# A change to a kernel

A Trainium2 kernel in raw Bass. Each change is traced through the code before it is run; then its result is given, and at the end why.

## The inputs

From the reference program:

~~~python
D_MODEL = 1024
BATCH = 1
SEQ = 128
DEPTH = 2
DEC_BATCH = 1
DEC_SEQ = 512
PAST_LEN = 128
GRID_W = 64
N_DIR = 2
N_ADA = 6
RMS_EPS = 1e-6
N_A_LAYERS = (DEPTH + 1) // 2
N_B_LAYERS = DEPTH // 2
A_HEADS = 8
A_DK = D_MODEL // 16
A_DV = D_MODEL // A_HEADS
A_CHUNK = 64
A_QK = A_HEADS * A_DK
A_V = A_HEADS * A_DV
A_COLS = 2 * A_QK + 2 * A_V + 2 * N_DIR * A_HEADS
B_HEAD_DIM = 64
B_HEADS = D_MODEL // B_HEAD_DIM
B_LORA_W = 64
B_LORA_A = 64
B_LORA_G = 128
B_DECAY_SCALE = 0.606531
B_LN_EPS = 64e-5
D_FF = 128 * ((8 * D_MODEL // 3 + 127) // 128)
N_EXPERTS = 8
TOP_K = 2
D_FF_EXPERT = D_FF // 2
kernel_name = 'bidir_mlstm_rwkv7_prefix_diffusion_step'
~~~

The reference program's inputs, by name, type and shape:

~~~text
x_prompt: float32 [1, 128, 1024]
x_sample: float32 [1, 512, 1024]
state_mlstm_C: float32 [1, 1, 2, 8, 64, 128]
state_mlstm_n: float32 [1, 1, 2, 8, 64]
state_mlstm_m: float32 [1, 1, 2, 8]
state_rwkv_S: float32 [1, 1, 2, 16, 64, 64]
c: float32 [1, 1024]
c_ctx: float32 [1024]
w_ada: float32 [2, 1024, 6144]
b_ada: float32 [2, 6144]
g_norm1: float32 [2, 1024]
g_norm2: float32 [2, 1024]
w_m_in: float32 [1, 1024, 3104]
b_m_in: float32 [1, 3104]
g_m_head: float32 [1, 1024]
w_m_out: float32 [1, 1024, 1024]
mu_rwkv: float32 [1, 6, 1024]
w_rkv: float32 [1, 3, 1024, 1024]
w_decay0: float32 [1, 2, 1024]
w_decay1: float32 [1, 2, 1024, 64]
w_decay2: float32 [1, 2, 64, 1024]
w_iclr0: float32 [1, 2, 1024]
w_iclr1: float32 [1, 2, 1024, 64]
w_iclr2: float32 [1, 2, 64, 1024]
w_gate1: float32 [1, 1024, 128]
w_gate2: float32 [1, 128, 1024]
k_k: float32 [1, 1024]
k_a: float32 [1, 1024]
r_k: float32 [1, 16, 64]
g_ln_x: float32 [1, 1024]
b_ln_x: float32 [1, 1024]
w_rwkv_out: float32 [1, 1024, 1024]
w_ff_gu: float32 [1, 1024, 5632]
w_ff_down: float32 [1, 2816, 1024]
w_router: float32 [1, 1024, 8]
b_router: float32 [1, 8]
w_exp_gu: float32 [1, 8, 1024, 2816]
w_exp_down: float32 [1, 8, 1408, 1024]
g_final: float32 [1024]
~~~

## The kernel

This version passes the check below. Parts that the changes do not touch are left out, as marked.

~~~python
from contextlib import ExitStack
import numpy as np
import concourse.bass as bass
from concourse import mybir
F32 = mybir.dt.float32
ALU = mybir.AluOpType
ACT = mybir.ActivationFunctionType
AX = mybir.AxisListType
P = 128
D = 1024
KT = D // P
LAT, CTX = 512, 128
TOK = LAT + CTX
HALVES = ((0, LAT), (LAT, TOK))
NADA = 6
EPS = 1e-6
AH, DK, DV = 8, 64, 128
CH = TOK // P
BH, HD = 16, 64
# ... lines 20 to 24 left out
NE = 8
ET = DFF // 2 // P
IN_TILES = 26
CAP = 192
RING = 3
ADA_SLOTS = 4
IN_SLABS = 13
EARLY = (0, 1, 2, 3, 4, 6, 7, 9, 10)
LATE = (5, 8, 11)
GROUPS = EARLY + LATE
# ... lines 35 to 45 left out
VEC = {}
# ... lines 47 to 55 left out
        self.sem, self.names, self.at = sem, names, {n: k + 1 for k, n in enumerate(names)}
# ... lines 57 to 83 left out
    for n, (c, kind) in enumerate(VK):
# ... lines 85 to 161 left out
def build(nc, A):
    with ExitStack() as ctx:
        def sb(name, shape, dtype=F32):
            return ctx.enter_context(nc.sbuf_tensor(name, shape, dtype))
        def sem(name):
            return ctx.enter_context(nc.semaphore(name))
# ... lines 168 to 173 left out
        mods = sb("mods", [P, 2, NADA, KT, 2])
# ... lines 175 to 177 left out
        rstd = sb("rstd", [P, TOK])
        NA = 34560
        arena = sb("arena", [P, NA])
        PS = ctx.enter_context(nc.psum_tensor("PS", [P, 8, 512], F32))
        psf = PS[:].rearrange("p b n -> p (b n)")
        def cst(name, rows=slice(0, P)):
            a, w = CONST[name]
            return const[rows, a:a + w]
        def vcol(name, k, n=1):
            a, _ = VEC[name]
            if isinstance(k, int):
                return vec[:, a + k:a + k + n]
            return vec[:, bass.ds(k + a, n)]
# ... lines 191 to 229 left out
        gi, gf = z[:, 0], z[:, 1]
# ... lines 231 to 356 left out
        hn2 = r(KT, TOK)
# ... lines 358 to 362 left out
        mx1, mx2, e12, p1, p2 = r(CH), r(CH), r(CH), r(CH), r(CH)
        rows_f, over = r(2, CH), r(1)
# ... lines 365 to 370 left out
        hnt = r(CH, D)
        out2 = r(CH, D)
        xg = r(2, D)
        yo = r(2, D)
        xe = r(KT, CAP)
        hide = r(ET, CAP)
# ... lines 377 to 382 stand in the diff
        slab_ready = [sem(f"slab_ready{k}") for k in range(RING)]
        tiles_done = sem("tiles_done")
# ... lines 385 to 388 left out
        ada_used, ada_copied, ada_t, ada_done = sem("ada_used"), sem("ada_copied"), sem("ada_t"), sem("ada_done")
# ... lines 390 to 394 left out
        BY_VECTOR = (tuple(range(KT)), (1, 3, 5, 7), (), (1, 3, 5, 7))
# ... lines 396 to 403 left out
        def seven_steps(name, dve_names, act_names=("c1",)):
            return tuple(Steps(sem(f"{name}_{e}"), list(n)) for e, n in (("pe", SEVEN), ("act", act_names), ("dve", dve_names), ("sums", SUMS), ("tokens", TOKENS)))
# ... lines 406 to 425 left out
        out_done = sem("out_done")
# ... lines 427 to 432 left out
        exp_in, exp_done = sem("exp_in"), sem("exp_done")
        y_ready = sem("y_ready")
# ... lines 435 to 440 left out
        xg_in, xg_t = sem("xg_in"), sem("xg_t")
        xe_act, xe_dve = sem("xe_act"), sem("xe_dve")
        turn_t, turned_act, turned_dve = sem("turn_t"), sem("turned_act"), sem("turned_dve")
        down_rows = sem("down_rows")
        dense_down = sem("dense_down")
# ... lines 446 to 456 stand in the diff
                                 ("rkv", [2] * 12), ("lora", [2, 1]), ("rout", [2] * 4), ("moe", [2] * 15 * NE)):
            base[name] = after[-1] if after else 0
            for t in slab_tiles:
                after.append((after[-1] if after else 0) + t)
# ... lines 461 to 474 left out
        LO, HI = slice(0, HT), slice(HT, TOK)
# ... lines 476 to 488 left out
        TURN_BANKS = (3, 5, 6)
        def tile_done(eng, name, t):
            eng.wait_ge(tiles_done, t + (base[name] + 1))
        def stream(sp, dram, first, count, width):
# ... lines 493 to 498 left out
            while k < count:
                rest = (count - k) // RING
# ... lines 501 to 523 left out
        def credit(eng, s, n):
            eng.sem_inc(s, n)
# ... lines 526 to 550 left out
        def _(sp):
# ... lines 552 to 566 left out
            sp.dma_start(vec[:], A["vec"]).then_inc(vec_in, 16)
            sp.dma_start(x[:], A["x"]).then_inc(loaded, 16)
            sp.dma_start(const[:, 0:FIRST_CONST], A["const"][:, 0:FIRST_CONST]).then_inc(loaded, 16)
            for s in slab_ready:
                sp.sem_inc(s, 16 * 48 // RING)
# ... lines 572 to 578 left out
            sp.dma_start(const[:, FIRST_CONST:], A["const"][:, FIRST_CONST:]).then_inc(loaded, 16)
# ... lines 580 to 582 left out
            sp.dma_start(wrouter[:], A["wrouter"]).then_inc(wrouter_in, 16)
# ... lines 584 to 593 left out
            sp.dma_start(A["m_out"][0:32], gf[0:32, TOK - 1:TOK], allow_slow_non_contiguous=True).then_inc(out_done, 16)
            sp.dma_start(A["m_out"][32:64], gf[32:64, LAT:LAT + 1], allow_slow_non_contiguous=True).then_inc(out_done, 16)
            mpe.wait(sp, "T14")
            sp.dma_start(Cst[:, :, 0, :], A["C0"]).then_inc(state_loaded, 16)
            in_dve.wait(sp, "C22", IN_SLABS - 1)
            in_act.wait(sp, "c1", IN_SLABS - 1)
            sp.dma_start(x[:], A["x"]).then_inc(x_back, 16)
# ... lines 601 to 604 left out
            sp.dma_start(A["C_out"], Cst[:, :, 1, :]).then_inc(out_done, 16)
            mdve.wait(sp, "hn9")
            late_load(9)
            sp.wait_ge(out_done, 48)
# ... lines 609 to 616 left out
            sp.dma_start(l2_first, A["l2"][0]).then_inc(l2_in, 16)
# ... lines 618 to 620 left out
            def l2_load(j):
                prep_pe.wait(sp, "gate", j - 1)
                sp.dma_start(l2, A["l2"][j]).then_inc(l2_in, 16)
            def rkv_load(j):
                if j > 1:
                    last_dve.wait(sp, "y", j - 2)
                sp.dma_start(rkv[j % 2], A["rkv_s"][j]).then_inc(rkv_in[j % 2], 16)
            def st_load(j):
                if j:
                    chain_pe.wait(sp, "y", j - 1)
                for n, u in enumerate((0, 17)):
                    sp.dma_start(St[:, u], A["S0"][j, :, n]).then_inc(st_in, 16)
            rkv_load(0)
            rkv_load(1)
            for j in range(KT):
# ... lines 636 to 643 left out
                sp.dma_start(A["S_out"][j], So).then_inc(st_out, 16)
                if j + 2 < KT:
                    rkv_load(j + 2)
            sp.wait_ge(st_out, 16 * KT)
            last_dve.wait(sp, "yg", KT - 1)
            sp.dma_start(slots, A["slots"]).then_inc(slots_in, 16)
# ... lines 650 to 655 stand in the diff
                for k in range(per):
                    slot = (n0 + k) % RING
                    sp.wait_ge(tiles_done, e * 30 + after[n0 + k - RING])
# ... lines 659 to 661 left out
                    else:
                        src = A["exd"][bass.ds(e * 4 + (k - ET), 1)].rearrange("a p n -> p (a n)")
                        w = SLAB
# ... lines 665 to 671 stand in the diff
            pool.wait_ge(loaded, 32)
            mpool.done(pool.memset(glow[0:64], 1.0), "ones")
            for d in range(2):
                rows = slice(32 * d, 32 * d + 32)
                heads = cst("ident")[rows, 32 * d:32 * d + AH].unsqueeze(2).to_broadcast([32, AH, 64])
                mpool.wait(pool, "pick0" if d else "ones")
                mpool.done(pool.tensor_copy(pick_pair[rows].rearrange("p (h n) -> p h n", h=AH), heads), f"pick{d}")
# ... lines 679 to 681 left out
            def one_hot_rows(d):
                rows = cst("ident")[bot, 64 + d * 32:64 + d * 32 + AH]
                return pool.tensor_copy(ng[bot, d], rows.unsqueeze(2).to_broadcast([64, AH, P]))
            def spread(n):
                d, c = MGRP[n]
                pick = cst("ident")[0:64, d * 32:d * 32 + AH].unsqueeze(2).to_broadcast([64, AH, P])
# ... lines 688 to 712 left out
            for u in range(NU):
                n, hf = u // 2, u % 2
                if hf and n + 2 < len(MGRP):
                    mpe.wait(pool, f"D{u}")
# ... lines 717 to 736 left out
            for q in range(NE * CAP // (3 * P)):
                pool.dma_start(A["rows"].rearrange("(q p a) n -> q p (a n)", p=P, a=3)[q], zeros).then_inc(zero_stored, 16)
# ... lines 739 to 761 left out
            dense = pool.value_load(rows_i[0:1, 2 * CH:2 * CH + 1], min_val=0, max_val=1)
            with pool.If(1 - dense):
                def rows(k, c):
                    return bass.IndirectOffsetOnAxis(ap=rows_i[:, k * CH + c:k * CH + c + 1].bitcast(mybir.dt.uint32), axis=0)
                for c in range(CH):
# ... lines 767 to 777 stand in the diff
            def norm(n):
                pe.wait_ge(norm_add, 5 * n + 5)
                for a, b in HALVES:
                    pe.matmul(stats[:, a:b], cst("ones"), sq_buf[n][:, 0, a:b], start=True, stop=False)
                pe.wait_ge(norm_sq, 8 * n + 7)
                for a, b in HALVES:
                    pe.matmul(stats[:, a:b], cst("ones"), sq_buf[n][:, 6, a:b], start=False, stop=False)
# ... lines 785 to 790 left out
            pe.sem_inc(tiles_done, 96)
# ... lines 792 to 866 left out
            for k in range(IN_SLABS):
# ... lines 868 to 871 left out
                if g:
                    if g > 2:
                        pe.wait_ge(ada_done, g - 1)
# ... lines 875 to 877 left out
            pe.wait_ge(ada_done, len(EARLY) - 1)
# ... lines 879 to 883 left out
            pe.wait_ge(ada_done, len(EARLY))
# ... lines 885 to 895 left out
            def spread_winter(pair):
                for lo, hi in HALVES:
                    for d in range(2):
                        rows = slice(32 * d, 32 * d + 32)
# ... lines 900 to 902 left out
            for n, (c, kind) in enumerate(VK):
                if n >= 4:
                    (mdve if VK[n - 4][1] == "k" else mact).wait(pe, f"T{n - 4}")
# ... lines 906 to 1075 left out
            def lora_mm(j, which):
                kind, cols, b = "wa".index(which[0]), LO if which[2:] == "lo" else HI, lora_bank(j, which)
# ... lines 1078 to 1356 left out
            def token_major(n):
                if n >= 5:
                    pe.wait_ge(hnt_ready, n - 4)
                c, half = n // 2, n % 2
# ... lines 1361 to 1368 left out
            pe.wait_ge(ada_copied, len(GROUPS))
# ... lines 1370 to 1384 left out
            for i in range(4):
                for t in range(2):
                    kt = 2 * i + t
                    for c in range(CH):
                        m = pe.matmul(PS[:, (1, 2, 6, 7)[i], t * 256:t * 256 + CAP], hnt[:, c, kt * P:(kt + 1) * P], place[:, c],
                                      start=c == 0, stop=c == CH - 1)
                m.then_inc(xg_t, 1)
            n0 = slab_n["pe"]
            pe.wait_ge(ada_done, len(GROUPS))
            pe.wait_ge(routes_ready, 1)
            dense = pe.value_load(rows_i[0:1, 2 * CH:2 * CH + 1], min_val=0, max_val=1)
            with pe.If(dense):
                pe.wait_ge(hnt_ready, 2 * CH)
                pe.wait_ge(comb_ready, 1)
                for e in range(NE):
                    pe.wait_ge(free["cb"], e + 1)
                    for c in range(CH):
                        m = pe.matmul(acc(e % 3)[:, c * P:(c + 1) * P], comb_w[:, c, e:e + 1].to_broadcast([P, P]), cst("ident"),
# ... lines 1403 to 1405 left out
                with pe.Fori(0, NE) as e:
# ... lines 1407 to 1423 left out
                    for h in range(2):
# ... lines 1425 to 1432 left out
                            m = mm_tile(pe, (2 * ET + o) % 3, lambda f: down_part(slots, f, q * P, P), lambda f, lo, hi: hid[:, f, lo:hi], ET)
                            m.then_inc(dense_down, 1)
# ... lines 1435 to 1440 stand in the diff
                        slot = (n0 + k) % RING
                        pe.wait_ge(slab_ready[slot], e * 80 + 16 * ((n0 + k) // RING + 1))
# ... lines 1443 to 1454 left out
                def turn(e):
                    pe.wait_ge(xg_in, e * 48)
                    pe.wait_ge(pair_used, e * ET + (9 - ET))
                    for n, b in enumerate(TURN_BANKS):
                        if n == 1:
                            pe.wait_ge(yo_act, e * 2)
                        if n == 2:
                            pe.wait_ge(yo_dve, e * 2)
# ... lines 1463 to 1466 left out
                def down(e, ahead):
                    at = lambda k: n0 + ET + k
                    for h in range(2):
                        a, b = ROWS_BANK[h], REST_BANK[h]
                        slots = [at(2 * h) % RING, at(2 * h + 1) % RING]
                        rows = lambda f, c0, n: pe.matmul(PS[:, a, c0:c0 + n], hide[:, f, 0:P], down_part(slots, f, c0, n), start=f == 0, stop=f == ET - 1)
                        rest = lambda f, q: pe.matmul(PS[64 * q:64 * q + 64, b, 0:256], hide[:, f, P:CAP], down_part(slots, f, 256 * q, 256), start=f == 0, stop=f == ET - 1)
                        for part in range(2):
                            n = at(2 * h + part)
                            pe.wait_ge(slab_ready[n % RING], e * 80 + (16 * (n // RING + 1) + ahead * 80))
                            if part == 0 and h == 0:
                                pe.wait_ge(yo_act, e * 2 + (2 * ahead + 1))
                                pe.wait_ge(yo_dve, e * 2 + (2 * ahead + 1))
                                pe.wait_ge(pair_used, e * ET + (ahead * ET + 1 + 6))
                            if part == 0 and h == 1:
                                pe.wait_ge(yo_act, e * 2 + (2 * ahead + 2))
                                pe.wait_ge(yo_dve, e * 2 + (2 * ahead + 2))
# ... lines 1484 to 1486 left out
                            if part == 1 and h == 0:
                                pe.wait_ge(pair_used, e * ET + (ahead * ET + 1 + ET))
                            if part:
                                rows(5, 256, 256)
                            for f in (range(0, 5), range(6, ET))[part]:
                                m = rows(f, 0, 512)
                            if part:
                                m.then_inc(down_rows, 1)
                                rest(5, 1)
                            else:
                                rows(5, 0, 256)
                            for f in (range(0, 5), range(6, ET))[part]:
                                rest(f, 0)
                                m = rest(f, 1)
                            if part == 0:
                                m = rest(5, 0)
                            m.then_inc(tiles_done, 2)
                gate_up(0, True)
                with pe.Fori(1, NE) as e:
                    turn(e)
# ... lines 1507 to 1530 stand in the diff
                for kt in range(KT):
                    if done:
                        act.wait_ge(done, at + kt + 1)
                    act.activation(buf[:, kt], x[:, kt], ACT.Square).then_inc(norm_sq, 1)
                norm_root(n)
            def norm_root(n):
                act.wait_ge(norm_sum, n + 1)
                act.activation(rstd[:], stats, ACT.Ln, bias=cst("eps"), scale=1.0 / D).then_inc(norm_ln, 1)
                act.wait_ge(norm_ln, n + 1)
                act.activation(rstd[:], rstd[:], ACT.Exp, scale=-0.5).then_inc(norm_std, 1)
            act.wait_ge(vec_in, 16)
            act.wait_ge(cond_zero, 1)
            act.activation(scond[:, :, 0:2], vcol("cond", 0, 2 * KT).rearrange("p (a b) -> p a b", b=2), ACT.Silu).then_inc(cond_ready, 1)
            act.wait_ge(loaded, 32)
            norm_a(0, hn)
            def copy_rows(group, bank):
# ... lines 1547 to 1549 left out
                act.activation(ada_rows[:, group % 2], PS[:, bank, 0:256], ACT.Copy).then_inc(ada_copied, 1)
            copy_rows(0, 0)
            copy_rows(1, 1)
            def copy_late(group):
                act.wait_ge(ada_used, group + 1)
                act.activation(late_rows[group], late_bank[group], ACT.Copy).then_inc(ada_copied, 1)
            def norm_b(n, buf, layer, which):
                for kt in range(KT):
                    act.wait_ge(norm_x, 8 * n + kt + 1)
                    for s, (lo, hi) in enumerate(HALVES[0:1] if kt in BY_VECTOR[n] else HALVES):
                        act.activation(buf[:, kt, lo:hi], buf[:, kt, lo:hi], ACT.Identity,
                                       bias=mods[:, layer, 3 * which, kt, s:s + 1],
                                       scale=gs[:, layer, which, kt, s:s + 1]).then_inc(norm_done, 2 if kt in BY_VECTOR[n] else 1)
            act.wait_ge(mods_ready, 1)
            norm_b(0, hn, 0, 0)
            R = slice(0, 64)
# ... lines 1566 to 1573 left out
            def row_weights():
# ... lines 1575 to 1581 left out
                for c in range(CH):
                    mact.done(act.activation(ws_r[R, c * P:(c + 1) * P], g_row[R, c * P:(c + 1) * P], ACT.Exp,
                                             bias=gend[R, c:c + 1]), f"ws{c}")
                mact.done(act.activation(dec[R], dec[R], ACT.Exp), "dec")
            b_at = VEC["b_in"][0]
            def finish_in(k):
                for n in (2 * k, 2 * k + 1):
                    in_dve.wait(act, "C22" if n % 2 else "C12", k)
                    if n < 18:
                        act.activation(z[:, n], z[:, n], ACT.Copy, scale=DK ** -0.5).then_inc(in_fin, 1)
# ... lines 1592 to 1608 left out
            for n, (c, kind) in enumerate(VK):
                if kind != "k":
                    mpe.wait(act, f"T{n}")
# ... lines 1612 to 1638 left out
            def residual_laps(n, buf, pe_steps, act_steps, dve_steps, u, tiles):
                for k in range(4):
# ... lines 1641 to 1644 left out
                    for kt in ((2 * k - 2, 2 * k - 1) if k else ()) + ((6, 7) if k == 3 else ()):
                        act.wait_ge(tiles, kt + 1)
                        act.activation(buf[:, kt], x[:, kt], ACT.Square).then_inc(norm_sq, 1)
# ... lines 1648 to 1665 left out
            for p in range(4):
# ... lines 1667 to 1670 left out
                for kt in (2 * p, 2 * p + 1):
                    act.wait_ge(ffd_tiles, kt + 1)
                    act.activation(hn1[:, kt], x[:, kt], ACT.Square).then_inc(norm_sq, 1)
# ... lines 1674 to 1823 left out
            residual_laps(3, hn2, ro_pe, ro_act, ro_dve, rout_u, rout_tiles)
            norm_root(3)
            norm_b(3, hn2, 1, 1)
            copy_late(11)
            for n in range(2 * CH):
                act.wait_ge(hnt_t, n + 1)
                act.activation(hnt[:, n // 2, (n % 2) * 512:(n % 2) * 512 + 512], PS[:, 3 + n % 5, :], ACT.Copy).then_inc(hnt_ready, 1)
            act.wait_ge(exp_in, 1)
            act.activation(e12, e12, ACT.Exp).then_inc(exp_done, 1)
            act.wait_ge(routes_ready, 1)
            dense = act.value_load(rows_i[0:1, 2 * CH:2 * CH + 1], min_val=0, max_val=1)
            with act.If(dense):
                credit(act, free["cb"], 3)
                for e in range(NE):
                    act.wait_ge(cb_full, e + 1)
                    act.activation(cb[:, e], acc(e % 3), ACT.Copy).then_inc(free["cb"], 1)
# ... lines 1840 to 1844 left out
            with act.Else():
# ... lines 1846 to 1849 left out
                def fetch(e):
                    act.dma_start(xg[:, 0], rows_of(e, 0, P)).then_inc(xg_in, 16)
                    for q in range(2):
                        act.dma_start(xg[64 * q:64 * q + 64, 1, 0:512], rows_of(e, P, CAP)[:, q * 512:(q + 1) * 512]).then_inc(xg_in, 16)
                credit(act, yo_act, 2)
                credit(act, yo_stored, 48)
                def expert(e, after):
                    for f in range(ET):
                        tile_done(act, "moe", e * 30 + (2 * f + 1))
                        act.activation(sge[:, f % 4], PS[:, f % 4, 0:CAP], ACT.Silu).then_inc(gate_done, 1)
                    if after:
                        act.wait_ge(turn_t, e * 3 + 1)
                        act.activation(xe[:, 0:4, 0:P], PS[:, TURN_BANKS[0], :].rearrange("p (t n) -> p t n", t=4), ACT.Copy).then_inc(turned_act, 1)
                        act.wait_ge(turn_t, e * 3 + 3)
                        rest = PS[:, TURN_BANKS[2], :].rearrange("p (j q n) -> p q j n", j=4, q=2)
                        act.activation(xe[:, :, P:CAP].rearrange("p (q j) n -> p q j n", q=2), rest, ACT.Copy).then_inc(turned_act, 1)
                    if after > 1:
                        fetch(e + 2)
                    act.wait_ge(yo_stored, e * 48 + 48)
                    for half in range(2):
                        act.wait_ge(down_rows, e * 2 + (half + 1))
                        act.activation(yo[:, 0, half * 512:half * 512 + 512], PS[:, ROWS_BANK[half], :], ACT.Copy).then_inc(yo_act, 1)
                    act.wait_ge(yo_act, e * 2 + 4)
                    act.dma_start(rows_of(e, 0, P), yo[:, 0]).then_inc(yo_stored, 16)
                    act.wait_ge(yo_dve, e * 2 + 4)
                    for q in range(2):
                        act.dma_start(rows_of(e, P, CAP).rearrange("r (h q c) -> r q h c", h=2, q=2)[:, q],
                                      yo[64 * q:64 * q + 64, 1, 0:512].rearrange("p (h c) -> p h c", h=2)).then_inc(yo_stored, 16)
                for i in (0, 2):
                    act.wait_ge(xg_t, i + 1)
                    src = PS[:, (1, 2, 6, 7)[i], :].rearrange("p (t n) -> p t n", t=2)[:, :, 0:CAP]
                    act.activation(xe[:, 2 * i:2 * i + 2], src, ACT.Copy).then_inc(xe_act, 1)
                act.wait_ge(scattered, 16 * 2 * CH)
                fetch(1)
                with act.Fori(0, NE - 2) as e:
                    expert(e, 2)
# ... lines 1886 to 1910 stand in the diff
            def link(ins):
                n_chain[0] += 1
                ins.then_inc(dve_chain, 1)
                dve.wait_ge(dve_chain, n_chain[0])
# ... lines 1915 to 1919 left out
            def context(n, buf, layer, which, kt):
                dve.wait_ge(norm_x, 8 * n + kt + 1)
                dve.tensor_scalar(buf[:, kt, LAT:TOK], buf[:, kt, LAT:TOK], gs[:, layer, which, kt, 1:2],
                                  mods[:, layer, 3 * which, kt, 1:2], ALU.mult, ALU.add).then_inc(norm_ctx, 1)
            def norm_v(n, buf, which=None):
                dve.wait_ge(norm_std, n + 1)
                for kt in range(KT):
                    dve.tensor_tensor(buf[:, kt], x[:, kt], rstd[:], ALU.mult).then_inc(norm_x, 1)
# ... lines 1928 to 1970 left out
            def other_blocks(k, out1, out2, u, pe_steps, dve_steps, bias=None):
# ... lines 1972 to 1978 left out
                dve.sem_inc(tiles_done, 2)
# ... lines 1980 to 1993 left out
            def residual_pair(k, layer, kind, u, n0, count, pe_steps, act_steps, dve_steps, sums, tiles, n, buf):
# ... lines 1995 to 2021 left out
                dve.sem_inc(tiles, 1)
# ... lines 2023 to 2026 left out
                dve.sem_inc(tiles_done, 2)
# ... lines 2028 to 2030 left out
                dve.sem_inc(tiles, 1)
# ... lines 2032 to 2034 left out
            def ada_columns(group, bank=None):
# ... lines 2036 to 2040 left out
                dve.tensor_tensor(out, src, b, ALU.add).then_inc(ada_done, 1)
# ... lines 2042 to 2047 left out
            dve.wait_ge(ada_done, 2)
            norm_scale(0, 0)
            dve.sem_inc(mods_ready, 1)
# ... lines 2051 to 2066 left out
            R = slice(0, 64)
# ... lines 2068 to 2127 left out
            mdve.done(dve.tensor_tensor(decx[R], cst("ident")[R, 0:64].unsqueeze(1).to_broadcast([64, CH, 64]),
                                        dec[R].unsqueeze(2).to_broadcast([64, CH, 64]), ALU.mult), "decx")
# ... lines 2130 to 2359 left out
            half = lambda d: slice(d * C64, (d + 1) * C64)
# ... lines 2361 to 2508 left out
            dve.tensor_copy(logit_rows[0:NE], psf[0:NE, 0:TOK]).then_inc(logits_copied, 1)
# ... lines 2510 to 2523 left out
            link(dve.tensor_tensor(one_hot, oh1, oh2, ALU.add))
            dve.sem_inc(onehot_ready, 1)
            link(dve.tensor_tensor(e12, mx2, mx1, ALU.subtract))
            dve.sem_inc(exp_in, 1)
            link(dve.tensor_scalar(eq, cd, float(-CAP), float(NE * CAP), ALU.mult, ALU.add))
            dve.wait_ge(counted, 1)
            link(dve.tensor_tensor(row_of, PS[:, 0, 0:CH * NE].rearrange("p (c e) -> p c e", c=CH), eq, ALU.add))
# ... lines 2531 to 2539 stand in the diff
            link(dve.tensor_tensor(where0, where0, one_hot[:, :, 0], ALU.mult))
            link(dve.tensor_scalar(where0, where0, -1.0, None, ALU.add))
# ... lines 2542 to 2546 left out
            dve.wait_ge(ada_done, 12)
            dve.wait_ge(exp_done, 1)
            link(dve.tensor_scalar(p1, e12, 1.0, None, ALU.add))
            link(dve.reciprocal(p1, p1))
            link(dve.tensor_tensor(p2, e12, p1, ALU.mult))
            dve.wait_ge(routes_ready, 1)
            dense = dve.value_load(rows_i[0:1, 2 * CH:2 * CH + 1], min_val=0, max_val=1)
            with dve.If(dense):
                link(dve.tensor_tensor(oh1, oh1, wide_(p1), ALU.mult))
                link(dve.tensor_tensor(oh2, oh2, wide_(p2), ALU.mult))
                dve.tensor_tensor(comb_w, oh1, oh2, ALU.add).then_inc(comb_ready, 1)
                credit(dve, free["moed"], 3)
                with dve.Fori(0, NE) as e:
# ... lines 2560 to 2570 left out
                dve.sem_inc(x_done, KT)
                for kt in range(1, KT - 2):
                    add_square(4, hn2, kt)
                dve.wait_ge(norm_std, 5)
                for kt in range(KT):
# ... lines 2576 to 2583 stand in the diff
                for i in (1, 3):
# ... lines 2585 to 2592 stand in the diff
                    if after:
                        dve.wait_ge(turn_t, e * 3 + 2)
                        dve.tensor_copy(xe[:, 4:8, 0:P], PS[:, TURN_BANKS[1], :].rearrange("p (t n) -> p t n", t=4)).then_inc(turned_dve, 1)
                    dve.wait_ge(yo_stored, e * 48 + 48)
                    for half in range(2):
                        tile_done(dve, "moe", e * 30 + (2 * ET + 4 * half + 3))
                        dve.tensor_copy(yo[:, 1, half * 256:half * 256 + 256], PS[:, REST_BANK[half], 0:256]).then_inc(yo_dve, 1)
# ... lines 2600 to 2642 stand in the diff
    p, f = np.arange(P)[:, None], np.arange(P)[None, :]
    def put(name, v):
        a, w = CONST[name]
        c[:, a:a + w] = v
    eye = (p == f)
    put("ident", eye)
    put("ones", 1)
# ... lines 2650 to 2676 left out
def layout(i):
# ... lines 2678 to 2684 left out
    for kind in range(2):
# ... lines 2686 to 2713 left out
    put("cond", np.stack([feat(a["c"][0]), feat(a["c_ctx"])], -1).reshape(P, 2 * KT))
    for name, key in (("b_ada", "b_ada"), ("gn1", "g_norm1"), ("gn2", "g_norm2"), ("gf", "g_final"), ("g_head", "g_m_head"),
# ... lines 2716 to 2718 left out
    put("b_in", feat(bi))
    put("b_router", a["b_router"][0][None, :])
    at = VEC["m0"][0]
# ... lines 2722 to 2732 stand in the diff
    c = np.ascontiguousarray
    return (c(y[LAT:][None]), c(y[:LAT][None]), c(C[None, None, ..., :DV]), c(C[None, None, ..., DV]), c(m[None, None]),
            c(S.reshape(1, 1, 2, BH, HD, HD)))
def declare(nc, arrays):
# ... lines 2737 to 2742 stand in the diff
    import concourse.bacc as bacc
    from concourse.bass_utils import run_bass_kernel_spmd
    arrays = layout(inputs)
# ... lines 2746 to 2749 left out
~~~

## The check

Each version is built for the chip and then run in the instruction-level simulator with its race detector on. The run must end, and the outputs must be finite and agree with the reference within bounds. A version can fail by a data race, a semaphore race, a deadlock, NaN or inf, wrong values, a read of memory that it has not written, or a refusal by the build. The simulator fills memory that was never written with NaN and refuses most reads of bytes that still belong to an earlier tile.

## Change 1, to the kernel above

~~~diff
--- before.py
+++ after.py
@@ -377,6 +377,9 @@
         sge = r(4, CAP)
         late_rows[11] = sge.rearrange("p a b -> p (a b)")[:, 0:256]
         slots, place, where0 = r(CAP), r(CH, CAP), r(CH)
+        ga2_row, gf_row = r(2, D), r(D)
+        ordered = r(2, CH)
+        pick, low_p, high_p, token_ms = (r(CH) for _ in range(4))
         rows_i = sb("rows_i", [P, 2 * CH + 1], mybir.dt.int32)
         vec_in, loaded, wrouter_in = sem("vec_in"), sem("loaded"), sem("wrouter_in")
         slots_in, placed = sem("slots_in"), sem("placed")
@@ -446,11 +449,12 @@
         gate_done, pair_used = sem("gate_done"), sem("pair_used")
         yo_act, yo_dve, yo_stored = sem("yo_act"), sem("yo_dve"), sem("yo_stored")
         gathered = [sem(f"gathered{c}") for c in range(CH)]
-        combine, outs_t, outs_used = sem("combine"), sem("outs_t"), sem("outs_used")
+        outs_t, outs_used = sem("outs_t"), sem("outs_used")
+        rows_moved, low_in, low_used, weighed, summed = (sem(n) for n in ("rows_moved", "low_in", "low_used", "weighed", "summed"))
         x_done = sem("x_done")
-        weighted, tok_sq, tok_sum, tok_ln, tok_std, y_all = (sem(n) for n in ("weighted", "tok_sq", "tok_sum", "tok_ln", "tok_std", "y_all"))
-        out_bank = lambda c, half: PS[:, 2 * (c % 2) + half, :].rearrange("p (t n) -> p t n", t=4)
-        tok_stats = lambda c: PS[:, 4 + c % 2, 0:P]
+        tok_steps, y_all = sem("tok_steps"), sem("y_all")
+        turned_at = lambda c, kt: psf[:, c % 4 * D + kt * P:c % 4 * D + (kt + 1) * P]
+        turned_of = lambda c: psf[:, c % 4 * D:(c % 4 + 1) * D]
         slab_n = {"sp": 0, "pe": 0}
         base, after = {}, []
         for name, slab_tiles in (("ada", [2] * 48), ("in", [2] * 13), ("mout", [2] * 4), ("ff", [2] * FT), ("ffd", [1] * 8),
@@ -650,6 +654,12 @@
             stream(sp, k8, 102, 2, W8)
             late_load(11)
             stream(sp, k8, 104, 1, W8)
+            sp.wait_ge(ada_done, len(GROUPS))
+            for n in range(2):
+                sp.dma_start(A["ga2_s"][n].rearrange("(kt p) -> p kt", p=P), mods[:, 1, 5, :, n], allow_slow_non_contiguous=True).then_inc(rows_moved, 16)
+            sp.wait_ge(rows_moved, 32)
+            sp.dma_start(gf_row, A["gf_row"].partition_broadcast(P)).then_inc(rows_moved, 16)
+            sp.dma_start(ga2_row.rearrange("p s n -> p (s n)"), A["ga2_s"].rearrange("s n -> (s n)").partition_broadcast(P)).then_inc(rows_moved, 16)
             with sp.Fori(0, NE) as e:
                 n0 = slab_n["sp"]
                 per = 15
@@ -665,7 +675,7 @@
                     sp.dma_start(ring[:, slot, 0:w], src).then_inc(slab_ready[slot], 16)
             for c in range(CH):
                 sp.wait_ge(y_ready, c + 1)
-                sp.dma_start(A["y"][:, :, c * P:(c + 1) * P], hn2[:, :, c * P:(c + 1) * P]).then_inc(out_done, 16)
+                sp.dma_start(A["y"][c], hnt[:, c]).then_inc(out_done, 16)
             sp.wait_ge(out_done, 48 + 16 * CH)
         @block.gpsimd
         def _(pool):
@@ -767,11 +777,14 @@
                     pool.wait_ge(hnt_ready, 2 * c + 2)
                     for k in range(2):
                         pool.indirect_dma_start(A["rows"], rows(k, c), hnt[:, c], None, bounds_check=NE * CAP - 1).then_inc(scattered, 16)
+                pool.wait_ge(yo_stored, 48 * NE)
+                for c in range(CH):
+                    pool.indirect_dma_start(hnt[:, c], None, A["rows"][0:(NE - 1) * CAP], rows(0, c),
+                                            bounds_check=(NE - 1) * CAP - 1).then_inc(low_in, 16)
                 pool.wait_ge(yo_stored, 48 * (NE + 1))
                 for c in range(CH):
-                    for k in range(2):
-                        pool.indirect_dma_start((hnt, out2)[k][:, c], None, A["rows"], rows(k, c),
-                                                bounds_check=NE * CAP - 1).then_inc(gathered[c], 16)
+                    pool.indirect_dma_start(out2[:, c], None, A["rows"], rows(1, c),
+                                            bounds_check=NE * CAP - 1).then_inc(gathered[c], 16)
         @block.tensor
         def _(pe):
             sq_buf = [hn, hn_f, hn1, hn2, hn2]
@@ -1435,6 +1448,13 @@
                         pe.wait_ge(dense_down, e * 8 + (4 * h + 4))
                         pe.sem_inc(tiles_done, 4)
                 norm(4)
+                pe.wait_ge(y_all, 1)
+                for c in range(CH):
+                    if c > 3:
+                        pe.wait_ge(y_ready, c - 3)
+                    for kt in range(KT):
+                        m = pe.transpose(turned_at(c, kt), hn2[:, kt, c * P:(c + 1) * P], cst("ident"))
+                    m.then_inc(outs_t, 1)
             with pe.Else():
                 def gate_up(e, first):
                     for k in range(ET):
@@ -1507,24 +1527,16 @@
                     down(e, -1)
                     gate_up(e, False)
                 down(NE - 1, 0)
-                def chunk_sum(c):
-                    pe.wait_ge(tok_sq, c + 1)
-                    if c > 1:
-                        pe.wait_ge(tok_ln, c - 1)
+                for c in range(CH):
+                    if c == 2:
+                        pe.wait_ge(yo_act, 2 + 2 * NE)
+                    if c == 3:
+                        pe.wait_ge(yo_dve, 2 + 2 * NE)
+                    if c > 3:
+                        pe.wait_ge(outs_used, c - 3)
                     for kt in range(KT):
-                        m = pe.matmul(tok_stats(c), cst("ones"), hn2[:, kt, c * P:(c + 1) * P], start=kt == 0, stop=kt == KT - 1)
-                    m.then_inc(tok_sum, 1)
-                for c in range(CH):
-                    pe.wait_ge(combine, 2 * c + 2)
-                    for half in range(2):
-                        if c > 1:
-                            pe.wait_ge(outs_used, 2 * (c - 2) + half + 1)
-                        for t in range(4):
-                            m = pe.transpose(out_bank(c, half)[:, t], hnt[:, c, (4 * half + t) * P:(4 * half + t + 1) * P], cst("ident"))
-                        m.then_inc(outs_t, 1)
-                    if c:
-                        chunk_sum(c - 1)
-                chunk_sum(CH - 1)
+                        m = pe.transpose(turned_at(c, kt), x[:, kt, c * P:(c + 1) * P], cst("ident"))
+                    m.then_inc(outs_t, 1)
         @block.scalar
         def _(act):
             def norm_a(n, buf, done=None, at=0):
@@ -1886,25 +1898,13 @@
                 expert(NE - 2, 1)
                 expert(NE - 1, 0)
                 act.preload_act_table_set("natural_log_exp_and_others")
-                def first_row(c):
-                    act.wait_ge(gathered[c], 32)
-                    act.activation(hnt[:, c], hnt[:, c], ACT.Copy, scale=p1[:, c:c + 1]).then_inc(weighted, 1)
-                def token_root(c):
-                    cols = rstd[:, c * P:(c + 1) * P]
-                    act.wait_ge(tok_sum, c + 1)
-                    act.activation(cols, tok_stats(c), ACT.Ln, bias=cst("eps"), scale=1.0 / D).then_inc(tok_ln, 1)
-                    act.wait_ge(tok_ln, c + 1)
-                    act.activation(cols, cols, ACT.Exp, scale=-0.5).then_inc(tok_std, 1)
-                for c in range(3):
-                    first_row(c)
                 for c in range(CH):
-                    if c:
-                        token_root(c - 1)
-                    act.wait_ge(x_done, 2 * c + 2)
-                    act.activation(hn2[:, :, c * P:(c + 1) * P], x[:, :, c * P:(c + 1) * P], ACT.Square).then_inc(tok_sq, 1)
-                    if c + 3 < CH:
-                        first_row(c + 3)
-                token_root(CH - 1)
+                    act.wait_ge(summed, c + 1)
+                    act.activation(hn2[:, 0:2].rearrange("p a n -> p (a n)")[:, 0:D], out2[:, c], ACT.Square, accum_out=token_ms[:, c:c + 1]).then_inc(tok_steps, 1)
+                    act.wait_ge(tok_steps, 3 * c + 1)
+                    act.activation(token_ms[:, c:c + 1], token_ms[:, c:c + 1], ACT.Ln, bias=cst("eps"), scale=1.0 / D).then_inc(tok_steps, 1)
+                    act.wait_ge(tok_steps, 3 * c + 2)
+                    act.activation(token_ms[:, c:c + 1], token_ms[:, c:c + 1], ACT.Exp, scale=-0.5).then_inc(tok_steps, 1)
         @block.vector
         def _(dve):
             n_chain = [0]
@@ -2531,9 +2531,11 @@
             for k, oh in enumerate((oh1, oh2)):
                 link(dve.tensor_tensor(eq, oh, row_of, ALU.mult))
                 link(dve.tensor_reduce(rows_f[:, k], eq, AX.X, ALU.add))
+            link(dve.tensor_tensor(ordered[:, 0], rows_f[:, 0], rows_f[:, 1], ALU.min))
+            link(dve.tensor_tensor(ordered[:, 1], rows_f[:, 0], rows_f[:, 1], ALU.max))
             link(dve.tensor_reduce(over, PS[:, 1, 0:NE], AX.X, ALU.max))
             link(dve.tensor_scalar(over, over, float(CAP), None, ALU.is_gt))
-            link(dve.tensor_copy(rows_i[:, 0:2 * CH], rows_f.rearrange("p k c -> p (k c)")))
+            link(dve.tensor_copy(rows_i[:, 0:2 * CH], ordered.rearrange("p k c -> p (k c)")))
             link(dve.tensor_copy(rows_i[:, 2 * CH:2 * CH + 1], over))
             dve.sem_inc(routes_ready, 1)
             link(dve.tensor_scalar(where0, row_of[:, :, 0], 1.0, None, ALU.add))
@@ -2576,8 +2578,9 @@
                     i = dve.scalar_tensor_tensor(out=hn2[:, kt], in0=x[:, kt], scalar=vcol("gf", kt), in1=rstd[:],
                                                  op0=ALU.mult, op1=ALU.mult)
                 i.then_inc(y_all, 1)
-                dve.wait_ge(y_all, 1)
-                dve.sem_inc(y_ready, CH)
+                for c in range(CH):
+                    dve.wait_ge(outs_t, c + 1)
+                    dve.tensor_copy(hnt[:, c], turned_of(c)).then_inc(y_ready, 1)
             with dve.Else():
                 dve.sem_inc(pair_used, 1)
                 credit(dve, yo_dve, 2)
@@ -2585,8 +2588,23 @@
                     dve.wait_ge(xg_t, i + 1)
                     src = PS[:, (1, 2, 6, 7)[i], :].rearrange("p (t n) -> p t n", t=2)[:, :, 0:CAP]
                     dve.tensor_copy(xe[:, 2 * i:2 * i + 2], src).then_inc(xe_dve, 1)
+                link(dve.tensor_tensor(pick, rows_f[:, 0], rows_f[:, 1], ALU.is_gt))
+                link(dve.tensor_tensor(low_p, p1, pick, ALU.mult))
+                link(dve.tensor_tensor(high_p, p2, pick, ALU.mult))
+                link(dve.tensor_tensor(p1, p1, low_p, ALU.subtract))
+                link(dve.tensor_tensor(p2, p2, high_p, ALU.subtract))
+                link(dve.tensor_tensor(high_p, p1, high_p, ALU.add))
+                link(dve.tensor_tensor(low_p, p2, low_p, ALU.add))
+                def weigh_low(c):
+                    if c == 0:
+                        dve.wait_ge(low_in, 16 * CH)
+                        dve.wait_ge(rows_moved, 64)
+                    dve.scalar_tensor_tensor(out=hnt[:, c], in0=hnt[:, c], scalar=low_p[:, c:c + 1], in1=ga2_row[:, int(c * P >= LAT)],
+                                             op0=ALU.mult, op1=ALU.mult).then_inc(low_used, 1)
                 def expert(e, after):
                     for f in range(ET):
+                        if not after and 0 <= f - 5 < CH:
+                            weigh_low(f - 5)
                         tile_done(dve, "moe", e * 30 + (2 * f + 1))
                         dve.wait_ge(gate_done, e * ET + (f + 1))
                         dve.tensor_tensor(hide[:, f], sge[:, f % 4], PS[:, f % 4, CAP:2 * CAP], ALU.mult).then_inc(pair_used, 1)
@@ -2600,43 +2618,32 @@
                 with dve.Fori(0, NE - 1) as e:
                     expert(e, True)
                 expert(NE - 1, False)
+                def base(c):
+                    dve.wait_ge(low_used, c + 1)
+                    dve.wait_ge(outs_t, c + 1)
+                    dve.tensor_tensor(hnt[:, c], turned_of(c), hnt[:, c], ALU.add).then_inc(outs_used, 1)
+                def weighed_high(c):
+                    dve.wait_ge(gathered[c], 16)
+                    dve.scalar_tensor_tensor(out=out2[:, c], in0=out2[:, c], scalar=high_p[:, c:c + 1], in1=ga2_row[:, int(c * P >= LAT)],
+                                             op0=ALU.mult, op1=ALU.mult).then_inc(weighed, 1)
+                def added(c):
+                    dve.wait_ge(weighed, c + 1)
+                    dve.wait_ge(outs_used, c + 1)
+                    dve.tensor_tensor(out2[:, c], out2[:, c], hnt[:, c], ALU.add).then_inc(summed, 1)
                 def scaled(c):
-                    cols = slice(c * P, (c + 1) * P)
-                    dve.wait_ge(tok_std, c + 1)
-                    for kt in range(KT):
-                        i = dve.scalar_tensor_tensor(out=hn2[:, kt, cols], in0=x[:, kt, cols], scalar=vcol("gf", kt), in1=rstd[:, cols],
-                                                     op0=ALU.mult, op1=ALU.mult)
-                    i.then_inc(y_ready, 1)
-                def combined(c):
-                    dve.wait_ge(gathered[c], 32)
-                    dve.wait_ge(weighted, c + 1)
-                    dve.scalar_tensor_tensor(out=hnt[:, c], in0=out2[:, c], scalar=p2[:, c:c + 1], in1=hnt[:, c],
-                                             op0=ALU.mult, op1=ALU.add).then_inc(combine, 2)
-                def added(c):
-                    cols, s = slice(c * P, (c + 1) * P), int(c * P >= LAT)
-                    for half in range(2):
-                        dve.wait_ge(outs_t, 2 * c + half + 1)
-                        for t in range(4):
-                            kt = 4 * half + t
-                            i = dve.scalar_tensor_tensor(out=x[:, kt, cols], in0=out_bank(c, half)[:, t], scalar=mods[:, 1, 5, kt, s:s + 1],
-                                                         in1=x[:, kt, cols], op0=ALU.mult, op1=ALU.add)
-                        i.then_inc(outs_used, 1)
-                        dve.wait_ge(outs_used, 2 * c + half + 1)
-                        dve.sem_inc(x_done, 1)
-                combined(0)
-                combined(1)
-                added(0)
-                combined(2)
-                added(1)
-                scaled(0)
-                combined(3)
-                added(2)
-                combined(4)
-                added(3)
-                scaled(1)
-                added(4)
-                for c in range(2, CH):
-                    scaled(c)
+                    dve.wait_ge(summed, c + 1)
+                    dve.wait_ge(tok_steps, 3 * c + 3)
+                    dve.scalar_tensor_tensor(out=hnt[:, c], in0=out2[:, c], scalar=token_ms[:, c:c + 1], in1=gf_row,
+                                             op0=ALU.mult, op1=ALU.mult).then_inc(y_ready, 1)
+                for c in range(CH):
+                    base(c)
+                for c in range(CH + 2):
+                    if c < CH:
+                        weighed_high(c)
+                    if 0 < c <= CH:
+                        added(c - 1)
+                    if c > 1:
+                        scaled(c - 2)
     return nc
 def constants():
     c = np.zeros((P, N_CONST), np.float32)
@@ -2722,11 +2729,12 @@
     v[0:AH, at], v[32:32 + AH, at] = a["state_mlstm_m"][0, 0, 0], a["state_mlstm_m"][0, 0, 1]
     out["vec"] = v
     out["const"] = constants()
+    out["gf_row"] = np.ascontiguousarray(a["g_final"].reshape(D))
     out["slots"] = np.ascontiguousarray(np.broadcast_to(np.arange(CAP, dtype=np.float32), (P, CAP)))
     return out
-OUTS = {"y": (P, KT, TOK), "C_out": (P, 2, 4 * (DV + 1)), "m_out": (64, 1), "S_out": (KT, P, 2, HD)}
+OUTS = {"y": (CH, P, D), "C_out": (P, 2, 4 * (DV + 1)), "m_out": (64, 1), "S_out": (KT, P, 2, HD)}
 def restore(r):
-    y = r["y"].transpose(1, 0, 2).reshape(D, TOK).T
+    y = r["y"].reshape(TOK, D)
     C = r["C_out"].reshape(2, DK, 2, 4, DV + 1).transpose(2, 3, 0, 1, 4).reshape(2, AH, DK, DV + 1)
     m = r["m_out"][:, 0].reshape(2, 32)[:, :AH]
     S = r["S_out"].reshape(KT, 2, HD, 2, HD).transpose(3, 0, 1, 4, 2)
@@ -2737,6 +2745,7 @@
     A = {n: nc.dram_tensor(f"in_{n}", a.shape, F32, kind="ExternalInput").ap() for n, a in arrays.items()}
     A.update({n: nc.dram_tensor(n, s, F32, kind="ExternalOutput").ap() for n, s in OUTS.items()})
     A["rows"] = nc.dram_tensor("expert_rows", (NE * CAP, D), F32, kind="Internal").ap()
+    A["ga2_s"] = nc.dram_tensor("ga2_s", (2, D), F32, kind="Internal").ap()
     A["rkv_s"] = nc.dram_tensor("rkv_s", (KT, P, 3, TOK), F32, kind="Internal").ap()
     return A
 def kernel(**inputs):
~~~

### Trace

1. Hunks in order.
- Arena: new `ga2_row`, `gf_row`, `ordered`, `pick`, `low_p`, `high_p`, `token_ms`.
- Semaphores `rows_moved, low_in, low_used, weighed, summed, tok_steps`; PSUM views `turned_at`, `turned_of`, two banks per chunk, `c % 4`.
- SP: `mods[:, 1, 5]` goes to DRAM `ga2_s` and back, broadcast; `gf_row` is loaded; the `y` store becomes token major from `hnt`.
- Pool: a low gather at `48 * NE` into `hnt`, a high gather at `48 * (NE + 1)` into `out2`.
- PE dense: transposes `hn2`. PE sparse: transposes `x`.
- ScalarE tail: Square with `accum_out`, Ln, Exp on `token_ms`.
- VectorE: `ordered` by min/max into `rows_i`; the dense copy-out; the weights `low_p`/`high_p`; `weigh_low`, `base`, `weighed_high`, `added`, `scaled`.
- Host: `gf_row`, `OUTS`, `restore`, `ga2_s`.

2. Arena growth is 2048 + 1024 + 10 + 20 = 3102 floats. The start of the `r` region is left out, so no total can be formed. Any overlay with earlier buffers is likewise unseen.

3. SP round trip. `sp.wait_ge(ada_done, len(GROUPS))` asks for 12; VectorE itself waits for `ada_done, 12` later. Can SP's stall starve a producer? Group 11 needs `late_load(11)` and the `k8` slabs, issued above. Only expert slabs are held back, and PE waits for the same 12 before the experts. No cycle. Two stores add 32 and `wait_ge(rows_moved, 32)` is their full total, which the Trainium skill (DMA: Bandwidth & Descriptors) requires before a dependent DMA. Two more loads reach 64, the value VectorE waits for. Each store moves 128 × 8 = 1024 elements, far below the descriptor limit.

4. Low gather. `yo_stored` starts with credit 48, and each expert adds 48. The value 384 = 48 × 8 means experts 0 to 6 have stored. Can expert 7's stores fill that count early? ScalarE waits `yo_stored, e * 48 + 48` = 384 before them, so no. The source is `A["rows"][0:1344]`, and expert 7 stores rows 1344 to 1535: disjoint. Two distinct experts per token make the smaller row at most 1343, so the bound holds. `hnt`'s earlier readers, the scatters, are covered by ScalarE's `scattered, 16 * 2 * CH`; PE's place matmuls are covered through `xg_t`.

5. High gather waits for 432, all stores. Each `gathered[c]` gets one DMA, and `wait_ge(gathered[c], 16)` is its full count. `low_in` gets 5 × 16 = 80 and the wait is 80.

6. Can `weigh_low` deadlock? It runs at f = 5..9 of expert 7 (`f - 5` = 0..4). It needs expert 6's stores, which ScalarE issues before expert 7 and which need VectorE's copies for expert 6, already issued. It proceeds.

7. PSUM in the sparse tail. c = 0 writes banks 0,1 and c = 1 writes 2,3 with no wait of their own. Who reads those banks last? VectorE's `hide` multiply for expert 7. `down(NE - 1, 0)` waits `pair_used, e * ET + (ahead * ET + 1 + ET)` = 77 + 12 = 89 = 1 + 88, all of them; each multiply follows its `gate_done`. Closed. c = 2 (banks 4,5) waits `yo_act` 18 and c = 3 (banks 6,7) waits `yo_dve` 18, each 2 + 16, the complete totals. `ROWS_BANK` and `REST_BANK` are left out; `turn` pairs bank 5 with `yo_act` and bank 6 with `yo_dve`, which agrees. c = 4 reuses 0,1 after `outs_used` 1, which is `base(0)`.

8. Dense tail. PE waits `y_all` 1, and c = 4 waits `y_ready` 1. VectorE copies after `outs_t` c + 1. Counts match. The dense norm's bank reads are ordered before `y_all` through `rstd`.

9. ScalarE tail. `tok_steps` goes 3c + 1, 3c + 2, 3c + 3, all on one engine, each wait exact: for c = 4 these are 13, 14, 15. The square output is 1280 floats sliced to 1024. `scaled(c)` waits `3 * c + 3` and `summed` c + 1, so `hnt[:, c]` is no longer read by `added`.

10. `def base(c)` makes `base` local to the VectorE function. `tile_done` is defined in `build` and keeps the dictionary. Direct uses of `base[...]` in VectorE's omitted lines cannot be seen; none is printed.

11. Do the weights follow the sorted rows? `rows_f[:, 0]` comes from `oh1` and `rows_f[:, 1]` from `oh2`. The dense branch multiplies `oh1` by `p1` and `oh2` by `p2`; the removed code scaled the row-0 gather by `p1`. So `rows_f[:, 0]` must carry `p1`.
`ordered[:, 0]` is the min. `rows(0, c)` gathers it into `hnt`, which is scaled by `low_p`.

12. Case pick = 0 (row0 < row1, say 200 and 900). The low row is row0 and needs p1.
- `low_p` = p1·0 = 0; `high_p` = p2·0 = 0.
- `p1` stays p1, `p2` stays p2.
- `high_p` = p1 + 0 = p1; `low_p` = p2 + 0 = p2.
The low row gets p2 and the high row gets p1: exchanged.

13. Case pick = 1 (900 and 200). The low row is row1 and needs p2.
- `low_p` = p1, `high_p` = p2; then `p1` = 0, `p2` = 0.
- `high_p` = 0 + p2; `low_p` = 0 + p1.
Low gets p1, high gets p2: exchanged again. Could the row order be reversed somewhere and undo this? `ordered` and `pick` both read the same `rows_f`, so the sign of the row numbering cannot matter. Nothing later swaps: `weighed_high` uses `high_p` on `out2`, gathered by `rows(1, c)`, the max.

14. Size of the error. p1 = 1/(1+e12) and p2 = e12·p1 with e12 = exp(mx2 − mx1) ≤ 1, so they differ for every token without a tie. The expert sum changes by (p1 − p2) times the difference of two expert outputs, times `ga2`, before the final norm. It is finite and touches all 640 tokens.

15. Weighing. Semaphores, banks and DRAM regions close on the printed lines; unseen are the bank constants, arena overlays and a possible `base` use. The exchanged weights are certain on every schedule of the sparse branch. The only escapes are an overflowing expert, which takes the dense branch, or loose bounds. The forecast is a finished run with wrong values in `y`.

Verdict before the run: it gives wrong values (chance of passing: 7 in 100).

### Result

The version deadlocked.

~~~text
DeadlockException: Deadlock detected!
simulate(): machine quiescent with 47 timeline(s) still parked — deadlock:
  core 0 I-15610: parked on SemWait { wait: SyncWait { sync_type: semaphore, id: 237, ant_name: Some("pair_used"), wait_mode: sem_ge_imm, wait_value: Some(2), wait_reg: None }, receive_overhead_ns: 29 }
  core 0 I-18141: parked on SemWait { wait: SyncWait { sync_type: semaphore, id: 108, ant_name: Some("tiles_done"), wait_mode: sem_ge_reg, wait_value: None, wait_reg: Some("Activation_tmp_18138") }, receive_overhead_ns: 8 }
[cut]
~~~

## Trying a fix

One timeline waits for `pair_used` 2, likely PE in its first `gate_up`; another, on the Activation side, waits for `tiles_done`. VectorE has given only `dve.sem_inc(pair_used, 1)`; its first `hide` multiply never ran. Between them the change put seven `link` calls. `link` raises `n_chain[0]` while the code is written out, so the two printed `link` calls under `dve.If(dense)` count although the sparse run skips them. With N increments before the branch, the `pick` link waits for at least N + 3 while `dve_chain` reaches N + 1. The repair starts both branches from one count, so it saves and restores it; this keeps every wait. Steps 12 and 13 show a second fault, exchanged weights; swapping the operands of `is_gt` makes `pick` 1 where row 0 is lower.

~~~diff
--- before.py
+++ after.py
@@ -2554,4 +2554,5 @@
             dve.wait_ge(routes_ready, 1)
             dense = dve.value_load(rows_i[0:1, 2 * CH:2 * CH + 1], min_val=0, max_val=1)
+            chained = n_chain[0]
             with dve.If(dense):
                 link(dve.tensor_tensor(oh1, oh1, wide_(p1), ALU.mult))
@@ -2583,4 +2584,5 @@
                     dve.tensor_copy(hnt[:, c], turned_of(c)).then_inc(y_ready, 1)
             with dve.Else():
+                n_chain[0] = chained
                 dve.sem_inc(pair_used, 1)
                 credit(dve, yo_dve, 2)
@@ -2589,5 +2591,5 @@
                     src = PS[:, (1, 2, 6, 7)[i], :].rearrange("p (t n) -> p t n", t=2)[:, :, 0:CAP]
                     dve.tensor_copy(xe[:, 2 * i:2 * i + 2], src).then_inc(xe_dve, 1)
-                link(dve.tensor_tensor(pick, rows_f[:, 0], rows_f[:, 1], ALU.is_gt))
+                link(dve.tensor_tensor(pick, rows_f[:, 1], rows_f[:, 0], ALU.is_gt))
                 link(dve.tensor_tensor(low_p, p1, pick, ALU.mult))
                 link(dve.tensor_tensor(high_p, p2, pick, ALU.mult))
~~~

The sparse links now wait for N + 1 to N + 7, exactly what `dve_chain` reaches, so the multiplies run and `pair_used` climbs. With `pick` 1, `low_p` ends as p1 and `high_p` as p2; with 0 they are p2 and p1, as the sorted rows need. No space or semaphore is added. The tail has not yet run: left-out bank constants, arena overlays of the new buffers and `accum_out` remain the risks, but its printed counts close. Chance of passing: 82 in 100.

The patched version passed the check.

The patched version passed, so the hang is gone and the tail's values agree within bounds; it was not run on a chip. It cures the fault, adds no order and gives up nothing of the change. The restored count and the swapped `is_gt` operands ran together. Swapping operands changes no wait, so the end of the hang is owed to the restored count; the need for the swap rests on the arithmetic of steps 12 and 13, since no run had the count mended and the weights still exchanged. Reading the `pair_used` wait as PE's in `gate_up` was a guess at left-out lines. The printed part of the message does not show VectorE parked on `dve_chain`; that wait is read from `link` and the printed calls. No other printed place needs the mend.

## Why change 1 failed

The rule comes from the code: a wait value made by a Python counter at build time must match the increments made on the path that runs, those before the branch included. A larger value can never be reached when, as here, the engine that waits makes every increment itself. The original kernel's printed `Else` had no `link`, so the surplus left by the dense arm met no wait there. The unsatisfiable wait is in the program itself, so a chip would hang too (not run).

The second fault has a rule of its own: once rows are sorted, each weight must follow its row through the same comparison, so the smaller row takes p1 exactly where `rows_f[:, 0]` is the smaller.

The trace in hindsight. Steps 11 to 13 read the seven new `link(...)` lines only for their arithmetic. Step 6 then declared of `weigh_low` that "It proceeds", and step 15 that semaphores close on the printed lines. No step opened `link` or asked what `n_chain[0]` holds when the `Else` arm is traced.

The exchanged weights of steps 12 and 13 are a real second fault by the arithmetic, but the first run never got that far. The patched version removes it by swapping the operands of `is_gt`. Step 15's claim that this fault is certain on every schedule of the sparse branch, with a finished run forecast, is therefore false: the hang comes before it.

To carry over. When a change adds semaphore-chained instructions to an arm of a runtime branch, or after the branch, check whether the wait value comes from a Python counter that an arm not taken also advanced while it was traced. Count the increments along each runtime path separately.
